# A change to a kernel

A Trainium2 kernel in raw Bass. Each change is traced through the code before it is run; then its result is given, and at the end why.

## The inputs

From the reference program:

~~~python
D_MODEL = 1024
BATCH = 1
SEQ = 256
DEPTH = 1
D_MIX = D_MODEL
HEAD_DIM = 64
D_RWKV = D_MIX // 2
D_NSA = D_MIX - D_RWKV
RWKV_HEADS = D_RWKV // HEAD_DIM
NSA_Q_HEADS = D_NSA // HEAD_DIM
NSA_KV_HEADS = 2
NSA_GROUP = NSA_Q_HEADS // NSA_KV_HEADS
D_KV = NSA_KV_HEADS * HEAD_DIM
LORA_W = 64
LORA_A = 64
LORA_G = 128
RWKV_SIZES = (D_RWKV, D_RWKV, D_RWKV, LORA_W, LORA_A, LORA_G)
N_RWKV_COLS = sum(RWKV_SIZES)
CMP_BLOCK = 32
CMP_STRIDE = 16
CMP_HIDDEN = 256
SEL_BLOCK = 64
SEL_TOPK = 16
WINDOW = 512
Q_BLOCK = 128
NSA_SIZES = (D_NSA, D_KV, D_KV, D_KV, D_KV, D_KV, D_KV, 3 * NSA_Q_HEADS)
N_NSA_COLS = sum(NSA_SIZES)
N_IN = N_RWKV_COLS + N_NSA_COLS
D_FF = -(-8 * D_MODEL // (3 * 256)) * 256
NORM_EPS = 1e-6
GN_EPS = 64e-5
NEG = -1e30
BIG = 1e30
DEPTH_2 = 2
EPS = 1e-6
BLOCK_Q = 128
D_FF_2 = 2816
GLA_HEADS = 4
GLA_DK = 64
GLA_DV = 128
GLA_GATE_RANK = 16
GLA_GATE_NORMALIZER = 16.0
GLA_CHUNK = 64
FOX_HEADS = 8
FOX_DH = 64
DSA_HEADS = 16
DSA_DH = 64
def setup_inputs(seed=0):
    out = dict(first_inputs(seed))
    for name, value in second_inputs(seed + 1).items():
        if name != "x":
            out[name + "_2"] = value
    return out
def setup_inputs(seed=0):
    import zlib
    import numpy as np
    out = dict(_drawn_inputs(seed))
    spreads = {}
    factors = {'rwkv_k_k': 2.725,
     'rwkv_lnx_w': 2.933,
     'rwkv_lnx_b': 4.095,
     'nsa_pe_k': 5.528,
     'gla_b_gate_2': 5.475,
     'gla_norm_g_2': 3.893,
     'mla_kv_norm_g_2': 8.0,
     'final_norm_g_2': 2.73}
    for name, (base, spread) in spreads.items():
        noise = np.random.default_rng([zlib.crc32(name.encode()), seed]).standard_normal(out[name].shape)
        drawn = base * np.exp(spread * noise) if base else spread * noise
        out[name] = __import__('jax').numpy.asarray(drawn.astype(out[name].dtype))
    for name, factor in factors.items():
        out[name] = (out[name] * factor).astype(out[name].dtype)
    return out
~~~

## The kernel

This version passes the check below. Parts that the changes do not touch are left out, as marked.

~~~python
from contextlib import ExitStack
import numpy as np
import concourse.bass as bass
from concourse import mybir
F32 = mybir.dt.float32
F32R = mybir.dt.float32r
U8 = mybir.dt.uint8
ALU = mybir.AluOpType
ACT = mybir.ActivationFunctionType
AX = mybir.AxisListType
P = 128
T, D = 256, 1024
TT, KC = T // P, D // P
F = 2816
FC = F // P
HD = 64
# ... lines 17 to 25 left out
BASE = {}
NSLOTS = 0
for _name, _n in SLOTS:
    BASE[_name] = NSLOTS
# ... lines 30 to 43 left out
IN_ITEMS = ([("col", 0), ("col", 1)] + [("col", b) for b in range(2, 6)] + [("zw", j) for j in range(4)]
            + [("za", j) for j in range(4)] + [("g", j) for j in range(4)] + [("col", b) for b in range(6, 22)]
            + [("tok", 0), ("tok", 1), ("gate", 0)])
EVEN_ITEMS = ([("small", 0)] + [("col", b) for b in range(4)] + [("gz", 0), ("gz", 1)]
              + [("tok", t, n) for n in range(3) for t in range(TT)] + [("col", b) for b in range(12, 24)])
GLA_AFTER = {("col", 12): 0, ("col", 13): 1, ("col", 14): 2}
FOX_FROM = 15
# ... lines 51 to 59 stand in the diff
LAST_LEVEL = (LEVELS - 2) * QUADS
HALF_FROM = 3 * QUADS
def build(nc, x_in, wstream, gains, consts_in, masks_in, scratch, out):
    ctx = ExitStack()
    with ctx:
# ... lines 65 to 67 left out
            return ctx.enter_context(nc.sbuf_tensor(name, shape, dt))
        def over(name, shape, under, skip=0):
# ... lines 70 to 76 stand in the diff
                 "A_read P_ps P_ev dM_ps M_ready MT_ps Mt_ready rhs_ps rhs_ev sa_ps sa_ev y_ps s_ps y_ev s_ev var_ready "
                 "grs_ready yn_ready ynT_ps ynT_ev cmp_z cmp_h cmp_row cmp_hT cmp_hact cmp_kv cmp_ready "
                 "gates_ready gates_ps gate_tok S_ps max_ready p_ready pT_ps npT_ev pT_ev0 pT_ev1 o_ps o_ready oT_ps gk_ab gk_cs "
# ... lines 80 to 83 left out
        xn = sb("xn", [P, TT, D])
# ... lines 85 to 87 left out
        gb = inh[:, 0:2 * D].rearrange("p (a b) -> p a b", b=D)
# ... lines 89 to 93 left out
        small = sb("small", [P, 256])
        WK = 20480
        wk = sb("wk", [P, WK])
        ps = [ctx.enter_context(nc.psum_tensor(f"ps{i}", [P, 512], F32)) for i in range(8)]
        def C(name, lo=0, hi=None):
            o, n = COL[name]
            return cst[:, o + lo:o + (n if hi is None else hi)]
# ... lines 101 to 108 left out
        ident = C("ident")
# ... lines 110 to 118 left out
        w_small = [over(f"even_small{i}", [P, KC * 40], "wk", 14336 + KC * 40 * i) for i in range(2)]
        wo_h = [over(f"out_h{i}", [P, SLOT], "wk", o) for i, o in enumerate((13312, 17408, 10240))]
# ... lines 121 to 130 stand in the diff
            return small[:, 24 + c:25 + c] if n == 3 else C("gain_c", KC * n + c, KC * n + c + 1)
        den, nmax, rden = small[:, 160:176], small[:, 12:16], small[:, 16:24]
        pr, pk, pv = W(0, 4, T), W(1024, 4, T), W(2048, 4, T)
        gg, kk, kp = W(3072, 4, T), W(4096, 4, T), W(1024, 4, T)
        sgm, agm = xn[:, 0, :].rearrange("p (a b) -> p a b", b=T), xn[:, 1, :].rearrange("p (a b) -> p a b", b=T)
        ytok = W(5120, TT, 512)
        tmp = W(5120, 4, T)
# ... lines 138 to 160 left out
        a_scale = W(8192, 4, T)
        mu_rest, k_a_rest = small[:, 224:238], small[:, 238:242]
# ... lines 163 to 184 left out
        def att_units(kind):
            units = []
# ... lines 187 to 231 left out
        fPp = inh[:, 2 * D:2 * D + 3 * T].rearrange("p (a n) -> p a n", a=3)
        fPT = [inh[:, 3 * T:4 * T], inh[:, 2 * D + 3 * T:2 * D + 4 * T]]
# ... lines 234 to 244 left out
        ckv = W(14080, 2, 256)
        cT = W(14592, 2, T)
# ... lines 247 to 252 stand in the diff
        for n, it in enumerate(EVEN_ITEMS):
            if it[0] == "col":
# ... lines 255 to 257 left out
        for n, it in enumerate(ODD_ITEMS):
# ... lines 259 to 263 left out
        UN = {k: att_units(k) for k in ("nsa", "fox", "dsa")}
        UB = {"nsa": 0, "fox": len(UN["nsa"]), "dsa": len(UN["nsa"]) + len(UN["fox"])}
        IB, n = {}, 0
# ... lines 267 to 276 left out
        def fox_steps(it):
            if it[0] == "col" and it[1] >= FOX_FROM:
                return 2 * (it[1] - FOX_FROM), 2 * (it[1] - FOX_FROM) + 1
# ... lines 280 to 286 stand in the diff
        PROJ_OF = {0: "in", 4: "even", 7: "odd"}
        NORM_AFTER_OUT = [1, 5, 8]
# ... lines 289 to 291 left out
        SUM = {1: 0, 2: 1, 3: 1, 4: 2, 5: 3, 6: 4, 7: 5, 8: 6, 9: 7}
        SQ_PARTS = {n: 3 if n in (0, 4, 7, 9) else 2 for n in range(10)}
        SQ0 = {n: sum(SQ_PARTS[m] for m in range(n)) for n in range(10)}
        PARTS = [(t, half) for t in range(TT) for half in range(2)]
# ... lines 296 to 329 left out
        def _(pe):
            def land(i):
                pe.wait_ge(s[f"land{i % RING}"], 16 * (i // RING + 1))
            def mm(o, l, r, start=True, stop=True):
                return pe.matmul(o, l, r, start=start, stop=stop, skip_group_check=True)
# ... lines 335 to 406 left out
            def ffn(f, norm):
# ... lines 408 to 434 left out
                pe.wait_ge(s["lo_b"], q + FC)
                pe.wait_ge(s["h_ready"], q + FC)
                for t, half in PARTS[0:3]:
                    down_part(FC - 1, t, half, False, True).then_inc(s["acc_done"], 1)
                first_T(n, 0)
                down_part(FC - 2, 1, 1, False, False).then_inc(s["down_done"], 1)
                first_T(n, 1)
                down_part(FC - 1, 1, 1, False, True).then_inc(s["down_done"], 1)
            def piece(o, j):
                t, half, ready, bank = PIECES[o][j]
                src, c0 = MIX[o]
                pe.wait_ge(s["o_ready"], ready)
                if o == 1:
                    if j == 0:
                        pe.wait_ge(s["item_ev"], IB["even"] + EVEN_ITEMS.index(("col", 11 + 1)))
                    else:
                        pe.wait_ge(s["y_lo"], Y0[o] + j)
                    for i in range(4):
                        k, t = half - c0 + i // 2, i % 2
                        last = pe.transpose(ps[bank][:, i * P:(i + 1) * P], src[:, t, k * P:(k + 1) * P], ident)
                    last.then_inc(s["oT_ps"], 1)
# ... lines 456 to 463 stand in the diff
                                        C("reverse") if o == 2 else ident)
                last.then_inc(s["oT_ps"], 1)
            def out_proj(o, b):
# ... lines 467 to 477 left out
                if o == 0:
                    pe.wait_ge(s["y_lo"], 1)
# ... lines 480 to 485 left out
                    pe.wait_ge(s["y_lo"], 2)
# ... lines 487 to 544 left out
            def freed(n, i):
                pe.wait_ge(s["item_ps"], n)
                pe.sem_inc(s[f"free{i % RING}"], 1)
            def w_in():
                b = BASE["w_in"]
                for n, it in enumerate(IN_ITEMS):
# ... lines 551 to 554 left out
                    elif it[0] in ("zw", "za", "g"):
                        if it == ("zw", 0):
                            pe.wait_ge(s["consts_loaded"], 16)
                            pe.wait_ge(s["lora_in"], 3)
# ... lines 559 to 562 left out
                    else:
                        pe.wait_ge(s["gate_lo"], 1)
                        for k in range(KC):
                            for m, (a, p) in enumerate(PASSES):
                                last = mm(bank[0:24, 0:T], w_gate[a][:, 24 * k:24 * k + 24], uT_r[p][:, k, :],
                                          k == 0 and m == 0, k == KC - 1 and m == 2)
# ... lines 569 to 580 stand in the diff
                            r = slice(32 * c, 32 * c + 32)
# ... lines 582 to 589 stand in the diff
                        for t in range(TT):
                            rwkv_tok(ps[t], pv, t)
# ... lines 592 to 616 left out
            def rwkv():
# ... lines 618 to 660 left out
                for t in range(TT):
# ... lines 662 to 692 left out
                    for c in range(4):
# ... lines 694 to 696 left out
                        for h in (2 * c, 2 * c + 1):
                            A, oh, hs = AA4[2 * t + h // 4], o[:, h % 2 * HD:(h % 2 + 1) * HD], slice(h * HD, (h + 1) * HD)
# ... lines 699 to 745 left out
            def compress():
# ... lines 747 to 749 left out
                for n in range(2):
                    for m in range(16):
                        piece = 16 * n + m
# ... lines 753 to 786 left out
            def fox(i):
                units, b = UN["fox"], UB["fox"]
# ... lines 789 to 815 left out
            def dsa(i):
                units, b = UN["dsa"], UB["dsa"]
                n = len(units)
# ... lines 819 to 835 stand in the diff
                                  a["v"][k // P], k == 0, k + P >= a["K"])
                    last.then_inc(s["o_ps"], 1)
# ... lines 838 to 845 stand in the diff
                for n, it in enumerate(EVEN_ITEMS):
                    q = IB["even"] + n
# ... lines 848 to 854 left out
                    elif it[0] == "gz":
                        if it[1] == 0:
                            pe.wait_ge(s["item_ev"], IB["even"] + 1)
# ... lines 858 to 864 left out
                    last.then_inc(s["item_ps"], 1)
# ... lines 866 to 915 left out
            def odd_in():
# ... lines 917 to 926 left out
                for n, it in enumerate(ODD_ITEMS):
# ... lines 928 to 964 left out
                    last.then_inc(s["item_ps"], 1)
# ... lines 966 to 971 left out
                    if it == ("qi", 0):
                        pe.wait_ge(s["item_ev"], IB["odd"] + ODD_ITEMS.index(("small", 0)) + 1)
# ... lines 974 to 976 left out
                    if it == ("qi", 3):
                        pe.wait_ge(s["c_n"], 1)
                        for c in range(2):
                            for t in range(TT):
                                last = pe.transpose(ps[3][:, c * T + t * P:c * T + (t + 1) * P],
                                                    ckv[:, t, c * P:(c + 1) * P], ident)
# ... lines 983 to 991 stand in the diff
            w_in()
# ... lines 993 to 1012 left out
        def _(act):
            cnt = {}
            def A(ins, name="a_step", n=1):
                cnt[name] = cnt.get(name, 0) + n
                ins.then_inc(s[name], n)
                act.wait_ge(s[name], cnt[name])
            def squares(n):
                parts = [(0, 0, D), (1, 0, 512), (1, 512, D)] if SQ_PARTS[n] == 3 else [(0, 0, D), (1, 0, D)]
                for i, (t, lo, hi) in enumerate(parts):
# ... lines 1022 to 1031 stand in the diff
                    if c % 4 == 0 or t and c % 2 == 0:
                        act.wait_ge(s["xT_ps"], 6 * TN[n] + (2 + c // 2 if t else c // 4) + 1)
                    act.mul(uT_r[0][:, c, t * P:(t + 1) * P], xT_at(n, t, c), gain_c(n, c)).then_inc(s["uT_hi"], 1)
            def norm(n):
                if n in (0, 4, 7):
                    squares(n)
                    split_hi(n, 0)
                    if n == 0:
                        hi_block("in", 0)
                    split_hi(n, 1)
                    for blk in range(1, LOOK[PROJ_OF[n]]):
                        hi_block(PROJ_OF[n], blk)
                else:
                    if n == 3:
                        act.wait_ge(s["g23_ready"], 1)
                    for t in range(TT):
                        split_hi(n, t)
                    if n == 1:
                        for i in range(2):
                            act.dma_start(gb[:, i, :], gains[:, i * D:(i + 1) * D]).then_inc(s[f"gain{i}"], 16)
                    if n == 3:
                        squares(2)
                    else:
                        squares(n)
# ... lines 1056 to 1065 left out
            def hi_a(f, c, r=0, rr=0):
# ... lines 1067 to 1071 left out
            def hi_b(f, c, r=0):
# ... lines 1073 to 1110 left out
            def w_in():
                act.wait_ge(s["rest_ready"], 2)
                for n, it in enumerate(IN_ITEMS):
                    q = IB["in"] + n
                    act.wait_ge(s["item_ps"], q + 1)
                    bank = ps[ITEM_BANK[q]][:, 0:T]
                    name, j = it
                    if name == "col" and j < 14:
                        if j >= 4:
                            act.wait_ge(s["raw_free"], j - 3)
                        act.copy(raw[:, j % 4, 1:257], bank).then_inc(s["raw_in"], 1)
# ... lines 1122 to 1125 left out
                        if j == 1:
                            act.wait_ge(s["shift_ready"], 2)
                            A(act.activation(td[0:64, :], lora[0:64, 0, :], ACT.Tanh), "lora_in")
                            A(act.copy(td[64:128, :], lora[64:128, 0, :]), "lora_in")
# ... lines 1130 to 1146 stand in the diff
                        z = (zk, zv)[j - 18]
                        for g in range(2):
# ... lines 1149 to 1152 left out
                    elif name == "col" and j in (20, 21):
                        for g in range(2):
                            r = slice(g * HD, (g + 1) * HD)
                            A(act.copy((ksT, kwT)[j - 20][r, g, :], bank[r, :]), "item_ev" if g else "a_step")
                    elif name == "tok":
# ... lines 1158 to 1164 stand in the diff
                    if it == ("col", 17):
                        for t in range(TT):
# ... lines 1167 to 1175 left out
            def decays(c):
                for t in range(TT):
                    tk = slice(t * P, (t + 1) * P)
                    i = 2 * c + t
                    for o, src, sc, b0 in ((E1, cs, -DECAY, 32), (E2, cs, DECAY, 40), (E3, csp, -DECAY, 32)):
                        act.activation(o[:, c, tk], src[:, c, tk], ACT.Exp, scale=sc,
                                       bias=small[:, b0 + i:b0 + i + 1]).then_inc(s["e_ready"], 1)
                if c == 3:
                    act.activation(small[:, 48:52], small[:, 52:56], ACT.Exp, scale=-DECAY).then_inc(s["e_ready"], 1)
# ... lines 1185 to 1224 left out
            def nsa(i):
                units = UN["nsa"]
                n = len(units)
                if 1 <= i < n + 1:
# ... lines 1229 to 1234 left out
                    act.activation(nPp[:, u % 3, 0:a["K"]], nSS[:, u % 3, 0:a["K"]], ACT.Exp, scale=-1.0,
                                   bias=nmax[:, u % 4:u % 4 + 1],
                                   accum_out=den[:, u % 16:u % 16 + 1]).then_inc(s["p_ready"], 1)
# ... lines 1238 to 1263 left out
            def piece(o, j):
                if PIECES[o][j] is None:
                    act.wait_ge(s[("rwkv_ready", "gla_ready")[o]], 2)
                    ins = act.copy(uT_r[0][:, 0:4, :], yT[:, 0:4, :])
                else:
                    t, half, _, bank = PIECES[o][j]
                    act.wait_ge(s["oT_ps"], YT0[o] + sum(p is not None for p in PIECES[o][:j + 1]))
                    if t == "heads":
                        ins = act.copy(uT_r[0][:, half:half + 2, :], ps[bank][:, :].rearrange("p (c n) -> p c n", c=2))
                    else:
                        ins = act.copy(uT_r[0][:, 4 * half:4 * half + 4, t * P:(t + 1) * P],
                                       ps[bank][:, :].rearrange("p (c n) -> p c n", c=4))
                ins.then_inc(s["y_hi"], 1)
            def w_hi(o, b, c):
                i = b + c // 3
                act.wait_ge(s[f"land{i % RING}"], 16 * (i // RING + 1))
                if c >= 3:
                    act.wait_ge(s["op_chunk"], KC * o + c - 2)
                f = c % 3 * D
                act.copy(wo_h[o][:, f:f + D], slot(i)[:, f:f + D]).then_inc(s["wo_hi"], 1)
# ... lines 1284 to 1298 left out
            def fox(i):
                units, b = UN["fox"], UB["fox"]
                n = len(units)
                if 1 <= i < n + 1:
# ... lines 1303 to 1306 left out
                    act.activation(fPp[:, u % 3, 0:a["K"]], fSS[:, u % 3, 0:a["K"]], ACT.Exp, scale=-1.0,
                                   bias=nmax[:, u % 4:u % 4 + 1],
                                   accum_out=den[:, u % 16:u % 16 + 1]).then_inc(s["p_ready"], 1)
                if 2 <= i < n + 2:
# ... lines 1311 to 1314 left out
                    act.copy(fPT[u % 2][:, 0:a["K"]], ps[2][:, 0:a["K"]]).then_inc(s["npT_ev"], 1)
            def dsa(i):
                units, b = UN["dsa"], UB["dsa"]
                n = len(units)
                if 1 <= i < n + 1:
# ... lines 1320 to 1325 left out
                    act.activation(fPp[:, u % 3, 0:a["K"]], fSS[:, u % 3, 0:a["K"]], ACT.Exp, scale=-1.0,
                                   bias=nmax[:, u % 4:u % 4 + 1],
                                   accum_out=den[:, u % 16:u % 16 + 1]).then_inc(s["p_ready"], 1)
                if 2 <= i < n + 2 and i % 2 == 0:
                    u, a = b + i - 2, units[i - 2]
# ... lines 1331 to 1337 stand in the diff
                    st = fox_steps(it)
                    if st:
                        fox(st[0])
                    act.wait_ge(s["item_ps"], q + 1)
# ... lines 1342 to 1368 left out
                    else:
                        _, t, w = it
                        lo, nn = (0, 256) if w == 0 else (256 + 384 * (w - 1), 384)
# ... lines 1372 to 1391 left out
            def gla_decays():
                act.wait_ge(s["gk_cs"], 1)
                for c in range(2):
                    for t in range(TT):
                        tk = slice(t * P, (t + 1) * P)
                        i = 2 * c + t
                        act.activation(gE1[:, c, tk], gcs[:, c, tk], ACT.Exp, scale=1 / 16.0,
                                       bias=small[:, 64 + i:65 + i]).then_inc(s["e_ready"], 1)
                        act.activation(gE2[:, c, tk], gcs[:, c, tk], ACT.Exp, scale=-1 / 16.0,
                                       bias=small[:, 72 + i:73 + i]).then_inc(s["e_ready"], 1)
# ... lines 1402 to 1409 left out
            def odd_in():
                for n, it in enumerate(ODD_ITEMS):
# ... lines 1412 to 1455 left out
                    if it == ("qi", 3):
                        act.wait_ge(s["c_ps"], 1)
# ... lines 1458 to 1472 stand in the diff
            w_in()
# ... lines 1474 to 1495 left out
            for half in range(2):
                hs = slice(half * 512, (half + 1) * 512)
# ... lines 1498 to 1501 left out
        def _(gp):
            cnt = {}
            def G(ins, name="g_step"):
                cnt[name] = cnt.get(name, 0) + 1
                ins.then_inc(s[name], 1)
                gp.wait_ge(s[name], cnt[name])
            def rsqrt(o, i, scale, eps, name):
                n = i.shape[1]
                G(gp.tensor_scalar(o, i, scale, eps, ALU.mult, ALU.add))
                G(gp.tensor_tensor(o, o, C("neg_half", 0, n), ALU.pow), name)
            def norm(n):
                o = rstd(n)
                gp.wait_ge(s["ss_ready"], SQ0[n] + 1)
                rsqrt(o[:, 0:1], ss[0], 1.0, 1e-6, "rstd_ready")
                gp.wait_ge(s["ss_ready"], SQ0[n] + 2)
                if SQ_PARTS[n] == 2:
                    rsqrt(o[:, 1:2], ss[1], 1.0, 1e-6, "rstd_ready")
                else:
                    G(gp.tensor_scalar(small[:, 9:10], ss[1], 1.0, 1e-6, ALU.mult, ALU.add))
                    gp.wait_ge(s["ss_ready"], SQ0[n] + 3)
                    G(gp.tensor_tensor(o[:, 1:2], ss[2], small[:, 9:10], ALU.add))
                    G(gp.tensor_tensor(o[:, 1:2], o[:, 1:2], C("neg_half", 0, 1), ALU.pow), "rstd_ready")
# ... lines 1524 to 1526 left out
            gp.wait_ge(s["first_loaded"], 16)
            G(gp.tensor_scalar(mu_rest, C("mu"), -1.0, 1.0, ALU.mult, ALU.add), "rest_ready")
            G(gp.tensor_scalar(k_a_rest, C("k_a"), -1.0, 1.0, ALU.mult, ALU.add), "rest_ready")
            norm(0)
            gp.wait_ge(s["masks_loaded"], 16)
# ... lines 1532 to 1535 left out
            gp.wait_ge(s["shift_ready"], 14)
# ... lines 1537 to 1539 left out
            gp.wait_ge(s["ab_ready"], 1)
            for k in range(QUADS):
                G(gp.tensor_copy(Mt[:, 4 * k:4 * k + 4, :], eye), "eye_ready")
                if k == 3:
                    gp.wait_ge(s["item_ps"], IB["in"] + len(IN_ITEMS))
                G(gp.memset(AA4[k], 0.0), "id_ready")
            for t in range(TT):
# ... lines 1547 to 1554 stand in the diff
            G(gp.memset(gA, 0.0), "id_ready")
            G(gp.memset(gS, 0.0), "id_ready")
            for t in range(TT):
                gp.wait_ge(s["var_ready"], 2 + t + 1)
# ... lines 1559 to 1564 left out
            gp.wait_ge(s["xT_ps"], 6 * TN[7] + 6)
            G(gp.memset(khT[1], 0.0), "pads_ready")
            gp.wait_ge(s["c_ss"], 2)
            rsqrt(small[:, 90:92], small[:, 88:90], 1.0 / 256, 1e-6, "c_rs")
            gp.wait_ge(s["t5_in"], 16)
            for i, a in enumerate(UN["dsa"]):
                u, K = UB["dsa"] + i, a["K"]
                gp.wait_ge(s["sel_ready"], i // 16 + 1)
                if i >= 4:
                    gp.wait_ge(s["max_ready"], u - 3)
# ... lines 1575 to 1578 left out
        def _(v):
            cnt = {}
            def V(ins, name="v_step"):
                cnt[name] = cnt.get(name, 0) + 1
                ins.then_inc(s[name], 1)
                v.wait_ge(s[name], cnt[name])
            def spread(n, r):
                for t in range(TT):
                    v.wait_ge(s["rstd_ready"], 2 * n + t + 1)
                    V(v.tensor_scalar(diag[:, t, :], ident, r[:, t:t + 1], None, ALU.mult), "diag_ready")
            def split_lo(n):
                for t in range(TT):
                    for c in range(KC):
                        step = 2 if t else 4
                        v.wait_ge(s["uT_hi"], 16 * TN[n] + KC * t + c // step * step + step)
                        tk = slice(t * P, (t + 1) * P)
# ... lines 1595 to 1611 stand in the diff
                    if n == 0:
                        lo_block("in", 0)
                    split_lo(n)
                else:
                    split_lo(n)
# ... lines 1617 to 1623 stand in the diff
            def lo_block(kind, blk):
                i = (BASE[kind_slot(kind)] + blk // 3) % RING
                v.wait_ge(s["hi_blk"], PB[kind] + blk + 1)
                f = blk % 3 * P
                view = lambda r: r[:, i, :].rearrange("p (k f) -> p k f", k=KC)[:, :, f:f + P]
                v.tensor_tensor(view(ring_r), view(ring), w_h[kind][blk // 3 % 2][:, :, f:f + P].bitcast(F32),
                                ALU.subtract).then_inc(s["lo_blk"], 1)
            def lo_a(f, c, r=0):
                q, i = FC * f, BASE[f"ffn{f}"] + c
                v.wait_ge(s["hi_a"], r + (q + c + 1))
                v.tensor_tensor(w_gu[:, c % 2, 1, :], slot(i)[:, 0:2 * D], w_gu[:, c % 2, 0, :].bitcast(F32),
                                ALU.subtract).then_inc(s["lo_a"], 1)
            def lo_b(f, c, r=0):
                q, i = FC * f, BASE[f"ffn{f}"] + c
                v.wait_ge(s["hi_b"], r + (q + c + 1))
                v.tensor_tensor(w_dn[:, c % 2, 1, :], slot(i)[:, 2 * D:3 * D], w_dn[:, c % 2, 0, :].bitcast(F32),
                                ALU.subtract).then_inc(s["lo_b"], 1)
                v.wait_ge(s["lo_b"], r + (q + c + 1))
                v.sem_inc(s[f"free{i % RING}"], 1)
            def residual(scale, n, last, value):
                for i, (t, half) in enumerate(PARTS):
                    if i < 3:
                        v.wait_ge(s["acc_done"], 3 * SUM[n] + i + 1)
# ... lines 1647 to 1649 left out
                    V(v.scalar_tensor_tensor(xs, ps[2 * t + half][:, :], scale, xs, ALU.mult, ALU.add), "x_done")
            def ffn(f, scale):
                q = FC * f
                def step(c, r=0):
# ... lines 1654 to 1656 left out
                    v.tensor_tensor(h, ps[4 + c % 2][:, 0:T], bc[:], ALU.mult).then_inc(s["gs_ready"], 1)
                    v.wait_ge(s["gu_ps"], r + (n + 1))
                    v.tensor_tensor(us[:], ps[6 + c % 2][:, 0:T], bc[:], ALU.mult).then_inc(s["us_ready"], 1)
                    v.wait_ge(s["us_ready"], r + (n + 1))
                    v.wait_ge(s["silu_ready"], r + (n + 1))
                    v.tensor_tensor(h, h, us[:], ALU.mult).then_inc(s["h_mul"], 1)
                    v.wait_ge(s["h_mul"], r + (n + 1))
                    if n >= 2:
                        v.wait_ge(s["down_done"], r + (n - 1))
                    v.tensor_copy(hr[:, 0, :], h).then_inc(s["h_hi"], 1)
                    v.wait_ge(s["h_hi"], r + (n + 1))
                    v.tensor_tensor(hr[:, 1, :], h, hr[:, 0, :].bitcast(F32), ALU.subtract).then_inc(s["h_ready"], 1)
# ... lines 1669 to 1682 left out
                    if c + 1 < FC:
                        lo_b(f, c + 1, r)
                lo_b(f, 0)
# ... lines 1686 to 1691 stand in the diff
                for c in range(2 + 4 * LOOPS, FC):
                    step(c)
                residual(scale, NORM_AFTER_FFN[f], "down_done", q + FC)
            def w_in():
                v.wait_ge(s["scan_in"], 3)
                order = {j: n for n, it in enumerate(IN_ITEMS) if it[0] == "col" for j in [it[1]]}
                def shift(js):
                    for j in js:
                        v.wait_ge(s["raw_in"], j + 1)
                        v.wait_ge(s["item_ev"], IB["in"] + order[j] + 1)
                        V(v.scalar_tensor_tensor(shifted[j], raw[:, j % 4, 0:256], C("mu", j, j + 1), shifted[j],
                                                 ALU.mult, ALU.add), "shift_ready")
                        v.sem_inc(s["raw_free"], 1)
                        if j == 10:
                            v.wait_ge(s["gate_hi"], 1)
                            v.tensor_tensor(w_gate[1][:, :], C("gate_w"), w_gate[0][:, :].bitcast(F32),
                                            ALU.subtract).then_inc(s["gate_lo"], 1)
                lo_block("in", 1)
                lo_block("in", 2)
                for j in range(6):
# ... lines 1712 to 1742 stand in the diff
                        V(v.tensor_tensor_scan(cs[:, c, tk], C("ones"), sgm[:, c, tk], 0.0, ALU.mult, ALU.add))
                V(v.tensor_tensor(csp, cs, sgm, ALU.subtract))
                mid = cs.rearrange("p c (t n) -> p (c t) n", t=2)
                V(v.tensor_scalar(small[:, 32:40], mid[:, :, 63], DECAY, None, ALU.mult))
# ... lines 1747 to 1752 stand in the diff
                lo_block("in", 18)
                v.wait_ge(s["bon_ps"], 1)
# ... lines 1755 to 1911 left out
            def dsa(i):
# ... lines 1913 to 1922 left out
                if i >= 3 and i % 2:
                    u, K = b + i - 2, UN["dsa"][i - 2]["K"]
# ... lines 1925 to 1931 stand in the diff
                V(v.reciprocal(rden, den[:, grp % 2 * 8:grp % 2 * 8 + 8]))
                V(v.tensor_tensor(odsa[:, g // 2, g % 2 * 512:(g % 2 + 1) * 512].rearrange("p (h n) -> p h n", h=8),
                                  ps[(3, 7)[g % 2]][:, :].rearrange("p (h n) -> p h n", h=8),
                                  rden.unsqueeze(2).to_broadcast([P, 8, HD]), ALU.mult), "o_ready")
            def piece(o, j):
                v.wait_ge(s["y_hi"], Y0[o] + j + 1)
                if PIECES[o][j] is None:
                    ins = v.tensor_tensor(uT_r[1][:, 0:4, :], yT[:, 0:4, :], uT_r[0][:, 0:4, :].bitcast(F32),
                                          ALU.subtract)
                else:
                    t, half, _, bank = PIECES[o][j]
                    n = 2 if t == "heads" else 4
                    at_ = ((slice(None), slice(half, half + 2), slice(0, T)) if t == "heads" else
                           (slice(None), slice(4 * half, 4 * half + 4), slice(t * P, (t + 1) * P)))
                    ins = v.tensor_tensor(uT_r[1][at_], ps[bank][:, :].rearrange("p (c n) -> p c n", c=n),
                                          uT_r[0][at_].bitcast(F32), ALU.subtract)
                ins.then_inc(s["y_lo"], 1)
            def w_lo(o, b, c):
                v.wait_ge(s["wo_hi"], KC * o + c + 1)
                i, f = (b + c // 3) % RING, c % 3 * D
                v.tensor_tensor(ring_r[:, i, f:f + D], ring[:, i, f:f + D], wo_h[o][:, f:f + D].bitcast(F32),
                                ALU.subtract).then_inc(s["wo_lo"], 1)
# ... lines 1954 to 2060 left out
            def odd_in():
# ... lines 2062 to 2103 left out
                for i in range(len(UN["dsa"]) + 2):
                    dsa(i)
                    if 1 <= i < 8 and i % 2:
# ... lines 2107 to 2118 stand in the diff
            rwkv()
            out_proj(0, BASE["w_out"])
# ... lines 2121 to 2139 left out
            v.wait_ge(s["ss_ready"], SQ0[9] + 1)
            for half in range(2):
                hs = slice(half * 512, (half + 1) * 512)
                V(v.tensor_tensor(xn[:, 1, hs], x[:, 1, hs], gb[:, 1, hs], ALU.mult), "xg_ready")
            v.wait_ge(s["rstd_ready"], 2 * 9 + 1)
            for half in range(2):
                hs = slice(half * 512, (half + 1) * 512)
# ... lines 2147 to 2256 left out
~~~

## The check

Each version is built for the chip and then run in the instruction-level simulator with its race detector on. The run must end, and the outputs must be finite and agree with the reference within bounds. A version can fail by a data race, a semaphore race, a deadlock, NaN or inf, wrong values, a read of memory that it has not written, or a refusal by the build. The simulator fills memory that was never written with NaN and refuses most reads of bytes that still belong to an earlier tile.

## Change 1, to the kernel above

~~~diff
--- before.py
+++ after.py
@@ -51,9 +51,11 @@
 ODD_ITEMS = ([("ki", 0), ("small", 0)] + [("ckv", t) for t in range(TT)] + [("qi", j) for j in range(4)]
              + [("q", 0), ("q", 1)] + [("kh", j) for j in range(4)] + [("q", 2), ("q", 3)]
              + [("vh", t, n) for t in range(TT) for n in range(2)]
-             + [it for j in range(4, 8) for it in (("q", j), ("kh", j))])
+             + [it for j in range(4, 7) for it in (("q", j), ("kh", j))] + [("kh", 7), ("q", 7)])
 DSA_STEPS = {4: (0, 1, 2, 3), 5: (4, 5, 6, 7), 6: (8, 9, 10, 11), 7: (12, 13)}
 DSA_LATER = 14
+LAG_FROM = 17
+OUT_WEIGHTS = [("q", 6), ("kh", 6), ("q", 7)]
 FIRST = COL["reverse"][0]
 RWKV_UNITS = 16
 QUADS = RWKV_UNITS // 4
@@ -70,7 +72,7 @@
             return nc.alloc_sbuf_tensor_at(name, shape, F32R, offset=at[under] + 4 * skip)
         names = ("x0_loaded x1_loaded first_loaded consts_loaded masks_loaded masks_ready gain0 gain1 land0 land1 "
                  "land2 land3 free0 free1 free2 free3 a_step v_step g_step ss_ready rstd_ready diag_ready x_done "
-                 "g23_ready xg_ready x2_done out0_ready out1_ready xT_ps acc_done bc_ps bc_ready gu_gate gu_ps gs_ready us_ready silu_ready h_mul h_hi h_ready down_done hi_a hi_b lo_a lo_b hi_blk lo_blk "
+                 "g23_ready xg_ready xg2_ready out0_ready out1_ready xT_ps acc_done bc_ps bc_ready gu_gate gu_ps gs_ready us_ready silu_ready h_mul h_hi h_ready down_done hi_a hi_b lo_a lo_b hi_blk lo_blk "
                  "small_hi small_lo gate_hi gate_lo uT_hi uT_lo rwkv_ready y_hi y_lo wo_hi wo_lo op_chunk "
                  "item_ps item_ev shift_ready lora_in rest_ready raw_in raw_free kk_sq a_scaled n2_ps kk_clamped kk_sqrt kk_inv inv_ps kk_ready rk_ready bon_ps "
                  "bonus_read pads_ready eye_ready csm_ready e_ready scan_in ab_ready tok_ps tok_ev id_ready A_ps Mm_ps "
@@ -121,10 +123,12 @@
         uT_r = [over("uT_h", [P, KC, T], "uT"), over("uT_l", [P, KC, T], "yT")]
         sg = wk[:, 12 * D:12 * D + 2 * T].rearrange("p (a b) -> p a b", a=2)
         ss = [small[:, 0:1], small[:, 1:2], small[:, 8:9]]
+        ss3 = [small[:, 242:243], small[:, 243:244]]
         diag = xn[:, 1, 0:2 * P].rearrange("p (t n) -> p t n", t=2)
         bc = sb("bc", [P, T])
         us = sb("us", [P, T])
         t5_row = xn[0:16, 1, 512:896]
+        xg2 = wk[:, 16 * D:18 * D].rearrange("p (t n) -> p t n", t=TT)
         def rstd(n):
             return small[:, 4:6] if n == 3 else small[:, 2:4]
         def gain_c(n, c):
@@ -247,6 +251,8 @@
         score = W(15104, T)
         bias16 = W(15360, 16, T)
         csc = W(7680, T)
+        def pT_bank(i):
+            return 6 if i % 2 and i >= 16 else 2
         USED = {"in": [{"col": [it[1]], "tok": [22, 23] if it[1] else []}.get(it[0], []) for it in IN_ITEMS],
                 "even": [[] for _ in EVEN_ITEMS], "odd": [[] for _ in ODD_ITEMS]}
         LOOK = {"in": 3, "even": 6, "odd": 6}
@@ -280,7 +286,7 @@
             return None
         K_ORDER = [[4, 5, 6, 7, 0, 1, 2, 3], [4, 5, 6, 7, 0, 1, 2, 3], list(range(KC))]
         PIECES = [[(0, 1, 3, 0), (1, 1, 6, 5), None], [("heads", 4, 7, 7), ("heads", 6, 8, 7), None],
-                  [(0, 0, 9, 4), (0, 1, 10, 5), (1, 0, 11, 6), (1, 1, 12, 4)]]
+                  [(0, 0, 9, 4), (0, 1, 10, 5), (1, 0, 11, 4), (1, 1, 12, 5)]]
         Y0, YT0 = [0, 3, 6], [0, 2, 4]
         MIX = [(onsa, 4), (ofox, 4), (odsa, 0)]
         TN = {n: i for i, n in enumerate([0, 1, 3, 4, 5, 6, 7, 8])}
@@ -456,8 +462,8 @@
                     return
                 if o == 2:
                     pe.wait_ge(s["item_ev"], IB["odd"] + len(ODD_ITEMS))
-                    if j == 3:
-                        pe.wait_ge(s["y_lo"], Y0[o] + 1)
+                    if j >= 2:
+                        pe.wait_ge(s["y_lo"], Y0[o] + j - 1)
                 for c in range(4):
                     k = 4 * half - c0 + c
                     last = pe.transpose(ps[bank][:, c * P:(c + 1) * P], src[:, t, k * P:(k + 1) * P],
@@ -569,12 +575,12 @@
                     last.then_inc(s["item_ps"], 1)
                     if (it[0] == "col" and it[1] % 3 == 2) or it == ("tok", 1):
                         freed(q + 1, b + 7 if it[0] == "tok" else b + it[1] // 3)
-                    if it == ("g", 3):
+                    if it == ("col", 6):
                         pe.wait_ge(s["kk_sq"], 4)
                         for c in range(4):
                             last = mm(ps[0][32 * c:32 * c + 32, 0:T], C("pair_ones")[:, 0:P:4], tmp[:, c, :])
                         last.then_inc(s["n2_ps"], 1)
-                    if it == ("col", 8):
+                    if it == ("col", 11):
                         pe.wait_ge(s["kk_inv"], 1)
                         pe.wait_ge(s["masks_loaded"], 16)
                         for c in range(4):
@@ -582,8 +588,9 @@
                             mm(ps[c][:, 0:T], spread_heads[r, :], tmp[r, 0, :]).then_inc(s["inv_ps"], 1)
                     if it == ("col", 14):
                         pe.wait_ge(s["rk_ready"], 1)
+                        pe.wait_ge(s["kk_ready"], 4)
                         for c in range(4):
-                            last = mm(ps[2 + c // 2][:, (c % 2) * T:(c % 2 + 1) * T], C("pair_ones"), tmp[:, c, :])
+                            last = mm(ps[2 + c // 2][:, (c % 2) * T:(c % 2 + 1) * T], C("pair_ones"), a_scale[:, c, :])
                         last.then_inc(s["bon_ps"], 1)
                     if it == ("col", 16):
                         pe.wait_ge(s["shift_ready"], 14)
@@ -819,17 +826,18 @@
                 if i < n:
                     u, a = b + i, units[i]
                     if i < 16:
-                        pe.wait_ge(s["item_ev"], IB["odd"] + ODD_ITEMS.index(("kh", i // 2)) + 1)
+                        pe.wait_ge(s["item_ev"], IB["odd"] + max(ODD_ITEMS.index((k, i // 2)) for k in ("q", "kh")) + 1)
                     if i == 0:
                         pe.wait_ge(s["idx_relu"], 16)
                         pe.wait_ge(s["c_ev"], 1)
                     if i >= 2:
                         pe.wait_ge(s["max_ready"], u - 1)
                     mm(ps[i % 2][:, 0:a["K"]], a["q"], a["k"]).then_inc(s["S_ps"], 1)
-                if i >= 3:
-                    u, a = b + i - 3, units[i - 3]
+                lag = 3 if i <= LAG_FROM else 4
+                if i >= 3 and i != LAG_FROM + 1:
+                    u, a = b + i - lag, units[i - lag]
                     pe.wait_ge(s[f"pT_ev{u % 2}"], (u - b) // 2 + 1)
-                    if i - 3 in (16, 24):
+                    if i - lag in (16, 24):
                         pe.wait_ge(s["o_ready"], u // 8 - 1)
                     for k in range(0, a["K"], P):
                         last = mm(ps[(3, 7)[u // 8 % 2]][:, u % 8 * HD:(u % 8 + 1) * HD], fPT[u % 2][:, k:k + P],
@@ -838,8 +846,10 @@
                 if 2 <= i < n + 2:
                     u, a = b + i - 2, units[i - 2]
                     pe.wait_ge(s["p_ready"], u + 1)
+                    if i == LAG_FROM + 1:
+                        pe.wait_ge(s["pT_ev1"], 8)
                     for k in range(0, a["K"], P):
-                        last = pe.transpose(ps[2][:, k:k + P], fPp[:, u % 3, k:k + P], ident)
+                        last = pe.transpose(ps[pT_bank(i - 2)][:, k:k + P], fPp[:, u % 3, k:k + P], ident)
                     last.then_inc(s["pT_ps"], 1)
             def even_in():
                 b = BASE["even_in"]
@@ -983,9 +993,10 @@
                         last.then_inc(s["c_ps"], 1)
                     if it[0] == "q" and it[1] >= 4:
                         dsa(DSA_STEPS[it[1]][-1])
-                for i in range(DSA_LATER, len(UN["dsa"]) + 3):
-                    if i in (16, 20, 29):
-                        piece(2, (16, 20, 29).index(i))
+                pe.wait_ge(s["item_ev"], IB["odd"] + len(ODD_ITEMS))
+                for i in range(DSA_LATER, len(UN["dsa"]) + 4):
+                    if i in (16, 21, 30):
+                        piece(2, (16, 21, 30).index(i))
                     dsa(i)
             pe.wait_ge(s["first_loaded"], 16)
             norm_T(0)
@@ -1022,10 +1033,11 @@
                     if n == 0:
                         act.wait_ge(s[f"x{t}_loaded"], 16)
                     elif n == 3:
-                        act.wait_ge(s["x2_done"], 2 * t + 2)
+                        act.wait_ge(s["xg2_ready"], 2 * t + 2)
                     else:
                         act.wait_ge(s["x_done"], 4 * SUM[n] + (2 if not t else 3 if hi == 512 else 4))
-                    A(act.activation(xn[:, 0, lo:hi], x[:, t, lo:hi], ACT.Square, scale=D ** -0.5, accum_out=ss[i]),
+                    A(act.activation(xn[:, 0, lo:hi], (xg2 if n == 3 else x)[:, t, lo:hi], ACT.Square, scale=D ** -0.5,
+                                     accum_out=ss3[i] if n == 3 else ss[i]),
                       "ss_ready")
             def split_hi(n, t):
                 for c in range(KC):
@@ -1130,17 +1142,18 @@
                             A(act.activation(tg, lora[:, 1, :], ACT.Sigmoid), "lora_in")
                     elif name == "zw":
                         A(act.activation(sgm[:, j, :], bank, ACT.Sigmoid, bias=C("w0", j, j + 1)), "item_ev")
+                    elif name == "za":
+                        A(act.activation(agm[:, j, :], bank, ACT.Sigmoid, bias=C("a0", j, j + 1)), "item_ev")
+                    elif name == "g":
+                        A(act.copy(gg[:, j, :], bank), "item_ev")
                         if j == 3:
+                            for c in range(4):
+                                act.activation(a_scale[:, c, :], agm[:, c, :], ACT.Identity, scale=C("k_a", c, c + 1),
+                                               bias=k_a_rest[:, c:c + 1]).then_inc(s["a_scaled"], 1)
                             act.wait_ge(s["shift_ready"], 6)
                             for c in range(4):
                                 act.activation(tmp[:, c, :], pk[:, c, :], ACT.Square, scale=C("k_k", c, c + 1)
                                                ).then_inc(s["kk_sq"], 1)
-                    elif name == "za":
-                        A(act.activation(agm[:, j, :], bank, ACT.Sigmoid, bias=C("a0", j, j + 1)), "item_ev")
-                        act.activation(a_scale[:, j, :], agm[:, j, :], ACT.Identity, scale=C("k_a", j, j + 1),
-                                       bias=k_a_rest[:, j:j + 1]).then_inc(s["a_scaled"], 1)
-                    elif name == "g":
-                        A(act.copy(gg[:, j, :], bank), "item_ev")
                     elif name == "col" and j < 18:
                         A(act.mul(qT[:, j - 14, :], bank, C("q_scale", j - 14, j - 13)), "item_ev")
                     elif name == "col" and j in (18, 19):
@@ -1158,7 +1171,7 @@
                         A(act.copy(vsw[:, j, :], bank), "item_ev")
                     else:
                         A(act.copy(glT[0:24, :], bank[0:24, :]), "item_ev")
-                    if it == ("col", 7):
+                    if it == ("col", 8):
                         act.wait_ge(s["kk_clamped"], 1)
                         A(act.activation(tmp[:, 0, :], tmp[:, 0, :], ACT.Sqrt), "kk_sqrt")
                     hi_after("in", n)
@@ -1331,7 +1344,7 @@
                     act.wait_ge(s["pT_ps"], u + 1)
                     if i >= 4:
                         act.wait_ge(s["o_ps"], u - 1)
-                    act.copy(fPT[0][:, 0:a["K"]], ps[2][:, 0:a["K"]]).then_inc(s["pT_ev0"], 1)
+                    act.copy(fPT[0][:, 0:a["K"]], ps[pT_bank(i - 2)][:, 0:a["K"]]).then_inc(s["pT_ev0"], 1)
             def even_in():
                 for n, it in enumerate(EVEN_ITEMS):
                     q = IB["even"] + n
@@ -1458,15 +1471,12 @@
                         for c in range(2):
                             A(act.mul(cT[:, c, :], ps[3][:, c * T:(c + 1) * T], C("kv_norm", c, c + 1)),
                               "c_ev" if c else "a_step")
-                    if it[0] == "q" and j == 7:
-                        w_hi(2, BASE["odd_out"], 0)
-                w_hi(2, BASE["odd_out"], 1)
+                    if it in OUT_WEIGHTS:
+                        w_hi(2, BASE["odd_out"], OUT_WEIGHTS.index(it))
                 for i in range(DSA_LATER, len(UN["dsa"]) + 2):
                     dsa(i)
-                    if i in (17, 21, 30):
-                        piece(2, (17, 21, 30).index(i))
-                    if i == 15:
-                        w_hi(2, BASE["odd_out"], 2)
+                    if i in (17, 22, 31):
+                        piece(2, (17, 22, 31).index(i))
             act.dma_start(cst[:, 0:FIRST], consts_in[:, 0:FIRST]).then_inc(s["first_loaded"], 16)
             act.wait_ge(s["first_loaded"], 16)
             norm(0)
@@ -1547,8 +1557,18 @@
                 gp.wait_ge(s["var_ready"], t + 1)
                 rsqrt(small[:, 96 + 8 * t:104 + 8 * t], small[:, 112 + 8 * t:120 + 8 * t], 1.0 / HD, 64e-5, "grs_ready")
             norm(1)
+            gp.wait_ge(s["gain0"], 16)
+            for i, (t, half) in enumerate(PARTS):
+                hs = slice(half * 512, (half + 1) * 512)
+                gp.wait_ge(s["x_done"], 4 * SUM[2] + i + 1)
+                G(gp.tensor_tensor(xg2[:, t, hs], x[:, t, hs], gb[:, 0, hs], ALU.mult), "xg2_ready")
             norm(2)
-            norm(3)
+            G(gp.tensor_tensor(small[:, 10:12], rstd(2), rstd(2), ALU.mult))
+            for t in range(TT):
+                o = rstd(3)[:, t:t + 1]
+                gp.wait_ge(s["ss_ready"], SQ0[3] + t + 1)
+                G(gp.tensor_tensor(o, ss3[t], small[:, 10 + t:11 + t], ALU.mult))
+                rsqrt(o, o, 1.0, 1e-6, "rstd_ready")
             norm(4)
             for k in fkT:
                 G(gp.memset(k, 0.0), "pads_ready")
@@ -1595,17 +1615,12 @@
                         v.scalar_tensor_tensor(uT_r[1][:, c, tk], xT_at(n, t, c), gain_c(n, c),
                                                uT_r[0][:, c, tk].bitcast(F32), ALU.mult, ALU.subtract
                                                ).then_inc(s["uT_lo"], 1)
-            def first_block(n):
-                v.wait_ge(s["gain0"], 16)
+            def first_block():
                 for t in range(TT):
-                    v.wait_ge(s["rstd_ready"], 2 * 2 + t + 1)
                     for half in range(2):
                         hs = slice(half * 512, (half + 1) * 512)
                         V(v.scalar_tensor_tensor(x[:, t, hs], x[:, t, hs], rstd(2)[:, t:t + 1], gb[:, 0, hs],
-                                                 ALU.mult, ALU.mult), "x2_done")
-                for t in range(TT):
-                    v.wait_ge(s["rstd_ready"], 2 * 3 + t + 1)
-                V(v.tensor_tensor(small[:, 6:8], rstd(2), rstd(3), ALU.mult))
+                                                 ALU.mult, ALU.mult))
             def norm(n):
                 if n in (0, 4, 7):
                     spread(n, rstd(n))
@@ -1617,7 +1632,8 @@
                     if n in (3, 6):
                         lo_a(NEXT_FFN[n // 2 - 1], 1)
                     if n == 3:
-                        first_block(n)
+                        v.wait_ge(s["rstd_ready"], 2 * 3 + 2)
+                        V(v.tensor_tensor(small[:, 6:8], rstd(2), rstd(3), ALU.mult))
                         spread(n, small[:, 6:8])
                     else:
                         spread(n, rstd(n))
@@ -1686,6 +1702,9 @@
                 v.wait_ge(s["bc_ready"], f + 1)
                 step(0)
                 step(1)
+                if f == 1:
+                    v.wait_ge(s["xg2_ready"], 2 * TT)
+                    first_block()
                 with v.Fori(0, 4 * LOOPS, 4) as r:
                     for j in range(4):
                         step(2 + j, r)
@@ -1712,31 +1731,7 @@
                     shift([j])
                     lo_block("in", j + 3)
                 lo_block("in", 9)
-                v.wait_ge(s["n2_ps"], 1)
-                V(v.tensor_scalar(tmp[:, 0, :], ps[0][:, 0:T], 1e-24, None, ALU.max), "kk_clamped")
-                shift([6])
-                lo_block("in", 10)
-                shift([7])
-                lo_block("in", 11)
-                v.wait_ge(s["kk_sqrt"], 1)
-                V(v.reciprocal(tmp[:, 0, :], tmp[:, 0, :]), "kk_inv")
-                shift([8])
-                lo_block("in", 12)
-                for c in range(4):
-                    v.wait_ge(s["inv_ps"], c + 1)
-                    V(v.scalar_tensor_tensor(kk[:, c, :], pk[:, c, :], C("k_k", c, c + 1),
-                                             ps[c][:, 0:T], ALU.mult, ALU.mult), "kk_ready")
-                v.wait_ge(s["a_scaled"], 4)
-                V(v.tensor_tensor(kp, a_scale, pk, ALU.mult))
-                shift([9])
-                lo_block("in", 13)
-                for c in range(4):
-                    V(v.scalar_tensor_tensor(tmp[:, c, :], pr[:, c, :], C("r_k", c, c + 1), kp[:, c, :],
-                                             ALU.mult, ALU.mult), "rk_ready" if c == 3 else "v_step")
-                shift([10])
-                lo_block("in", 14)
-                shift([11])
-                lo_block("in", 15)
+                v.wait_ge(s["item_ev"], IB["in"] + IN_ITEMS.index(("zw", 3)) + 1)
                 for c in range(4):
                     for t in range(TT):
                         tk = slice(t * P, (t + 1) * P)
@@ -1747,6 +1742,28 @@
                 V(v.tensor_scalar(small[:, 40:48], mid[:, :, 63], -DECAY, None, ALU.mult))
                 V(v.tensor_tensor(small[:, 52:56], cs[:, :, 127], cs[:, :, 63], ALU.subtract))
                 V(v.tensor_tensor(small[:, 52:56], small[:, 52:56], cs[:, :, 191], ALU.add), "csm_ready")
+                v.wait_ge(s["a_scaled"], 4)
+                V(v.tensor_tensor(kp, a_scale, pk, ALU.mult))
+                for c in range(4):
+                    V(v.scalar_tensor_tensor(a_scale[:, c, :], pr[:, c, :], C("r_k", c, c + 1), kp[:, c, :],
+                                             ALU.mult, ALU.mult), "rk_ready" if c == 3 else "v_step")
+                shift([6])
+                lo_block("in", 10)
+                v.wait_ge(s["n2_ps"], 1)
+                V(v.tensor_scalar(tmp[:, 0, :], ps[0][:, 0:T], 1e-24, None, ALU.max), "kk_clamped")
+                shift([7])
+                lo_block("in", 11)
+                shift([8])
+                lo_block("in", 12)
+                v.wait_ge(s["kk_sqrt"], 1)
+                V(v.reciprocal(tmp[:, 0, :], tmp[:, 0, :]), "kk_inv")
+                for j in range(9, 12):
+                    shift([j])
+                    lo_block("in", j + 4)
+                for c in range(4):
+                    v.wait_ge(s["inv_ps"], c + 1)
+                    V(v.scalar_tensor_tensor(kk[:, c, :], pk[:, c, :], C("k_k", c, c + 1),
+                                             ps[c][:, 0:T], ALU.mult, ALU.mult), "kk_ready")
                 for j in range(12, 14):
                     shift([j])
                     lo_block("in", j + 4)
@@ -1925,7 +1942,7 @@
                     v.wait_ge(s["pT_ps"], u + 1)
                     if i >= 4:
                         v.wait_ge(s["o_ps"], u - 1)
-                    V(v.tensor_copy(fPT[1][:, 0:K], ps[2][:, 0:K]), "pT_ev1")
+                    V(v.tensor_copy(fPT[1][:, 0:K], ps[pT_bank(i - 2)][:, 0:K]), "pT_ev1")
             def dsa_result(g):
                 grp = UB["dsa"] // 8 + g
                 v.wait_ge(s["o_ps"], 8 * (grp + 1))
@@ -2107,12 +2124,12 @@
                         top8(1)
                     if i == 8:
                         selected(1)
-                    if i in (10, 18, 26):
+                    if i in (10, 19, 27):
                         dsa_result(i // 8 - 1)
-                    if i in (13, 15, 16):
-                        w_lo(2, BASE["odd_out"], (13, 15, 16).index(i))
-                    if i in (19, 22, 31):
-                        piece(2, (19, 22, 31).index(i))
+                    if i in (11, 12, 13):
+                        w_lo(2, BASE["odd_out"], i - 11)
+                    if i in (18, 23, 32):
+                        piece(2, (18, 23, 32).index(i))
                 dsa_result(3)
             norm(0)
             w_in()
~~~

### Trace

Step 1. Hunks in order.
- ODD_ITEMS: the last pair becomes ("kh",7), ("q",7). LAG_FROM and OUT_WEIGHTS are added.
- Names: `x2_done` is replaced by `xg2_ready`.
- `ss3` = small 242:244; `xg2` = wk columns 16384:18432.
- `pT_bank`: PSUM bank 6 for odd i >= 16, otherwise bank 2.
- PIECES[2] banks become 4,5,4,5, and the PE `piece` wait moves with them.
- PE w_in: n2 moves to after col 6 and inv to after col 11. bon waits `kk_ready` 4 and reads `a_scale`.
- PE dsa: lag 3 becomes 4 after i=17, with a `pT_ev1` wait at 18. The odd tail is renumbered.
- ACT squares: n=3 reads `xg2` and accumulates into `ss3`.
- ACT w_in: `a_scaled` and `kk_sq` both move to g 3. The sqrt moves to col 8.
- ACT dsa and pieces: banks and indices change; `w_hi(2, ...)` comes earlier.
- GpSimd: computes `xg2`, and rstd 3 from `ss3` times rstd 2 squared.
- DVE: `first_block` moves into ffn 1. In w_in the scans, `kp` and the r_k product come early, and `kk` comes late.
- DVE dsa: bank and index changes.

Step 2. Norm 2/3 values. The old x2 was x*rstd2*g, and rstd3 came from its mean square. Now `xg2 = x*gb[0]`, `ss3` is its mean square, and small 10:12 holds rstd2 squared. The product plus eps to the power -0.5 gives the same quantity. `rstd_ready` reaches 6 after norm(2) and 8 after the new loop, which meets DVE's `2 * 3 + 2`. `x_done` is awaited at 5, 6, 7, 8 in PARTS order, which are the four residual parts after ffn 0. `ss3` is separate from `ss`, so squares(3) cannot spoil sums that norm(2) still reads.

Step 3. Can `first_block` in ffn 1 overwrite x under a reader? GpSimd's reads are closed by `v.wait_ge(s["xg2_ready"], 2 * TT)`. ACT's squares(2) are covered because DVE waited `rstd_ready` 8, which follows `ss_ready` for both norms. The transposes of x precede step(0), whose gate matmuls need uT. `gain0` was awaited by GpSimd before its xg2 increments. Whether wk 16384:18432 is free throughout ffn 0 and ffn 1 rests on left-out layout lines. The printed `w_small` ends at 14976, and `wo_h[1]`, which starts at 17408, belongs to a later phase.

Step 4. DSA lag. PE at i=17 multiplies unit 14, at 18 none, at 19 unit 15, and at the last trip i=n+3 unit n-1, so no unit is skipped. At i=18 unit 16 is transposed into bank 2, whose last occupant is unit 15. DVE's read of it is closed by `pe.wait_ge(s["pT_ev1"], 8)`. At i=19 unit 17 goes to bank 6. From then on each transpose follows an AV matmul that waited for that bank's previous copy. In the fPT reuse, `o_ps >= u - 1` covers unit u-2.

Step 5. Pieces of o=2. j=2 reuses bank 4 after `y_lo` Y0+1, and j=3 reuses bank 5 after Y0+2. DVE `piece` increments in that order, after reading each bank, so the banks are closed. `dsa_result` at 10, 19, 27 selects groups 0, 1, 2.

Step 6. PE banks in w_in. n2 writes bank 0, and DVE reads it for `kk_clamped`. inv writes banks 0 to 3 after `kk_inv`, which follows that read. bon writes banks 2 and 3, which DVE reads in the `kk` loop; `pe.wait_ge(s["kk_ready"], 4)` closes it. The PE read of `a_scale` is ordered after the r_k writes by `rk_ready`. ITEM_BANK's contents are left out.

Step 7. Question: does the early `kp` disturb anything that still needs pk? The layout lines are unchanged:
`pr, pk, pv = W(0, 4, T), W(1024, 4, T), W(2048, 4, T)` and
`gg, kk, kp = W(3072, 4, T), W(4096, 4, T), W(1024, 4, T)`.
So `kp` and `pk` are the same 1024 columns, and `V(v.tensor_tensor(kp, a_scale, pk, ALU.mult))` destroys pk in place. In the old order DVE made `kk` from pk first. Its chain also passed `n2_ps`, which follows PE's wait on `kk_sq` 4, so ACT's squares were finished.

Step 8. New ACT order at g 3: four Identity activations incrementing `a_scaled` to 4, then `act.wait_ge(s["shift_ready"], 6)`, then four Squares reading `pk[:, c, :]` and incrementing `kk_sq`. New DVE order: shifts 0 to 5, lo blocks to 9, the zw 3 `item_ev`, the scans, `v.wait_ge(s["a_scaled"], 4)`, and the write of `kp`. The value 4 of `a_scaled` is reached before the first Square starts. Between that wait and the write DVE waits on nothing that follows a Square: `n2_ps` is awaited only after `kp`, the r_k loop, shift 6 and lo block 10.

Could an earlier wait cover it? `shift_ready` orders DVE before ACT, the opposite direction. The zw 3 event precedes g 3 on ACT's queue. `V` waits only on the semaphore that its own DVE instruction increments. So ACT's read of pk 1024:2048 and DVE's write of it are unordered. The Trainium skill's architecture overview says engines run in parallel and are ordered only by semaphores, and calls unsynced access to one memory a real hazard.

They also overlap in time if DVE is already parked on `a_scaled`. Four Squares of 256 elements on ACT start as that wait opens, while the 1024-element multiply runs on DVE.

Step 9. Even with lucky timing, the later loop `V(v.scalar_tensor_tensor(kk[:, c, :], pk[:, c, :], C("k_k", c, c + 1), ps[c][:, 0:T], ...), "kk_ready")` reads pk after it became kp. `kk` is then multiplied by the extra `a_scale` factor, while the norm in `ps[c]` came from the original pk, or from a mixture. That gives finite wrong values behind the race.

Step 10. Other points in w_in. `a_scale` is overwritten by the r_k product only after `kp` read it, on the same engine with a `V` wait. ACT writes tmp 0 with the sqrt after `kk_clamped`, and the order holds. At col 11 PE waits `kk_inv`, which DVE reaches after shift 8, so no cycle shows. `k_a_rest` was written before ACT's `rest_ready` 2 wait.

Step 11. Weighing. The pk/kp WAR in w_in lies on every schedule as an unordered pair and is met early, before any output exists. The wrong `kk` is certain too, but shows only in the final comparison. The race detector should report first: ACT's Square reading pk against DVE's write of kp. The forecast is a data race, with wrong values as the fallback.

Verdict before the run: it fails with a data race (chance of passing: 3 in 100).

### Result

The version failed with a data race.

~~~text
RaceCondition: Single-core race (core 0)
READ(wk) without proper synchronization with prior op WRITE(wk) which is Activation instruction #70, but this READ is only synchronized with Activation instructions through #68.
Prior Instruction I-7497 : ACT Activation out=[dt.float32@wk_set+256:[[20480, 128], [1, 256]]] in=[dt.float32@ps7_set:[[512, 128], [1, 256]], 0, dt.float32@small_set+231:[[256, 128], [1, 1]], 0] func=ActivationFunctionType.Identity  update:S[item_ev]++1
Current Instruction I-9912 : DVE TensorScalarPtr wait:S[v_step]>=14 out=[dt.float32@wk_set+8448:[[20480, 128], [1, 256]]] in=[dt.float32@wk_set+256:[[20480, 128], [1, 256]], dt.float32@cst_set+271:[[4662, 128], [1, 1]], dt.float32@wk_set+1280:[[20480, 128], [1, 256]]] op0=AluOpType.mult reverse0=False op1=AluOpType.mult reverse1=False apply_transpose=False is_tensor_scalar_addr=False is_scalar_tensor_tensor=True is_tensor_tensor_scan=False negate_second_output=False  update:S[v_step]++1
~~~

## Trying a fix

The message pairs ACT's Identity write of wk 256 onward with DVE's read there. Scale small+231 is `mu_rest` column 7, so the write evacuates ("col", 7) into `pr` block 1; the read is the r_k product at c = 1, writing `a_scale` at 8448. DVE is ordered behind ACT only through #68, and the write is #70. The change moved this product ahead of `shift([6])`, although `pr` blocks 0 to 3 likely come from cols 6 to 9: only their shifts wait for `item_ev` and finish the mix. The same move puts `kp` before `kk`, which still needs `pk` in the shared columns 1024:2048, as step 9 found. A repair must place the product after shift 9 and `kp` after `kk`. Behind the `kk` loop both hold; moving only the product leaves `kk` wrong.

~~~diff
--- before.py
+++ after.py
@@ -1743,9 +1743,4 @@
                 V(v.tensor_tensor(small[:, 52:56], cs[:, :, 127], cs[:, :, 63], ALU.subtract))
                 V(v.tensor_tensor(small[:, 52:56], small[:, 52:56], cs[:, :, 191], ALU.add), "csm_ready")
-                v.wait_ge(s["a_scaled"], 4)
-                V(v.tensor_tensor(kp, a_scale, pk, ALU.mult))
-                for c in range(4):
-                    V(v.scalar_tensor_tensor(a_scale[:, c, :], pr[:, c, :], C("r_k", c, c + 1), kp[:, c, :],
-                                             ALU.mult, ALU.mult), "rk_ready" if c == 3 else "v_step")
                 shift([6])
                 lo_block("in", 10)
@@ -1765,4 +1760,9 @@
                     V(v.scalar_tensor_tensor(kk[:, c, :], pk[:, c, :], C("k_k", c, c + 1),
                                              ps[c][:, 0:T], ALU.mult, ALU.mult), "kk_ready")
+                v.wait_ge(s["a_scaled"], 4)
+                V(v.tensor_tensor(kp, a_scale, pk, ALU.mult))
+                for c in range(4):
+                    V(v.scalar_tensor_tensor(a_scale[:, c, :], pr[:, c, :], C("r_k", c, c + 1), kp[:, c, :],
+                                             ALU.mult, ALU.mult), "rk_ready" if c == 3 else "v_step")
                 for j in range(12, 14):
                     shift([j])
~~~

Shifts 6 to 11 now precede the product, and `kk` reads `pk` before `kp` replaces it. PE needs `rk_ready` only at col 14, while DVE's `kk` loop needs `inv_ps` from col 11, so no cycle appears; `kp` still precedes shift 12 and thus `shift_ready` 14. Counts stay the same. The risk is a hidden second fault: the placement of `xg2`, `cs` or small 10:12 in left-out lines, or the new bank 6 and unit lag in dsa. Chance of passing: 69 in 100.

The patched version passed the check.

The run confirms that the patched order has no race and gives right values; it was not run on a chip. The patch cures the fault. It gives up the early `kp` and r_k product, and keeps the early scans and the product in `a_scale`. "A repair must place ... `kp` after `kk`" is too strong: scaling `pk` into `kk` before `kp` would also do. Which columns fill `pr` was guessed beyond column 7. Moving `kp` was not tested alone.

## Why change 1 failed

In the passing kernel the loop stood after `shift([9])`: each shift waits on `item_ev` for its column and then adds the `mu` term. Trip c=0 raised no report, yet likely used an unmixed column 6. By the skill's overview, engines run in parallel and only semaphores order them. A chip would read stale or unmixed `pr`, so it is harmed. An in-place `kp` also has to follow the last use of `pk`.

The trace in hindsight. The race was forecast for a wrong cause: no step noticed that `pr` is read before its shifts.

Step 8 goes wrong at "Could an earlier wait cover it?": its answer leaves out the `hi_blk` wait of `lo_block("in", 9)`, which its own list puts before the write of `kp`. The message puts DVE through #68, and the Squares precede column 6's and 7's raw copies, the latter before #70, so all Squares fall before #68. Between the write of `kp` and the reported read DVE waits only on its own `v_step`, so it was already ordered through #68 when it wrote `kp`. `hi_after` is left out, but the message settles this. Step 8's "unordered" and overlap claims, and step 11's "unordered pair" and the report it expects from it, fall with it.

Step 9's main point stands: `kk` would read `pk` after `kp` replaced it, though the failing run stopped before a comparison. Its "or from a mixture" and "behind the race" do not stand, because the Squares had finished and the norm came from the original `pk`. The patched version lacks that fault, since `kp` follows the `kk` loop. Steps 3 and 6 rested on left-out layout and `ITEM_BANK`; the patched version keeps those lines and passed.

To carry over. When a computation is moved earlier, list every operand, not only the one sharing a buffer, and find what orders the computation behind that operand's last writer, here the shift of that column. For each buffer that it writes, find what orders it behind the last use of the old contents.
